# A change to a kernel

A Trainium2 kernel in Tile. Each change is traced through the code before it is run; then its result is given, and at the end why.

## The inputs

From the reference program:

~~~python
D_MODEL = 1024
BATCH = 1
SEQ = 256
DEPTH = 2
N_MIXERS = 2
N_EVEN = (DEPTH + 1) // 2
N_ODD = DEPTH // 2
MLA_HEADS = 16
QK_NOPE = 64
QK_ROPE = 32
V_DIM = 64
Q_LORA = 384
KV_LORA = 256
MLA_IN = Q_LORA + KV_LORA + QK_ROPE
ROPE_THETA = 10000.0
Q_BLOCK = 128
NEG_INF = -1e30
S5_GROUP = 16
S5_GROUPS = D_MODEL // S5_GROUP
S5_STATE = 64
DT_MIN = 0.001
DT_MAX = 0.1
D_FF = 2816
N_EXPERTS = 8
TOP_K = 2
D_FF_EXPERT = 3584
EPS = 1e-6
kernel_name = "hybrid_mla_s5_moe_trunk"
~~~

The reference program's inputs, by name, type and shape:

~~~text
x: float32 [1, 256, 1024]
positions: int32 [1, 256]
mix_norm: float32 [2, 1024]
ffn_norm: float32 [2, 1024]
final_norm: float32 [1024]
mla_w_in: float32 [1, 1024, 672]
mla_q_norm: float32 [1, 384]
mla_w_uq: float32 [1, 384, 1536]
mla_kv_norm: float32 [1, 256]
mla_w_ukv: float32 [1, 256, 2048]
mla_w_o: float32 [1, 1024, 1024]
ffn_w_gate: float32 [1, 1024, 2816]
ffn_w_up: float32 [1, 1024, 2816]
ffn_w_down: float32 [1, 2816, 1024]
s5_w_in: float32 [1, 1024, 1024]
s5_lambda_re: float32 [1, 64, 64]
s5_lambda_im: float32 [1, 64, 64]
s5_log_dt: float32 [1, 64]
s5_b_re: float32 [1, 64, 64, 16]
s5_b_im: float32 [1, 64, 64, 16]
s5_c_re: float32 [1, 64, 16, 64]
s5_c_im: float32 [1, 64, 16, 64]
s5_d: float32 [1, 64, 16]
s5_w_glu: float32 [1, 1024, 2048]
moe_w_router: float32 [1, 1024, 8]
moe_w_gate: float32 [1, 8, 1024, 3584]
moe_w_up: float32 [1, 8, 1024, 3584]
moe_w_down: float32 [1, 8, 3584, 1024]
~~~

## The kernel

This version passes the check below. Parts that the changes do not touch are left out, as marked.

~~~python
import math
from contextlib import ExitStack, nullcontext
import numpy as np
import concourse.bass as bass
import concourse.tile as tile
from concourse import mybir
from concourse._compat import with_exitstack
F32 = mybir.dt.float32
F32R = mybir.dt.float32r
BF16 = mybir.dt.bfloat16
I32 = mybir.dt.int32
AF = mybir.ActivationFunctionType
ALU = mybir.AluOpType
AX = mybir.AxisListType
PSUM = bass.MemoryType.PSUM
P = 128
D = 1024
KB = D // P
TOK = 256
TB = TOK // P
EPS = 1e-6
HEADS = 16
NPAIR = HEADS // 2
QL, KVL, PE = 384, 256, 32
SCALE = 1.0 / math.sqrt(96.0)
DFF = 2816
NFB = DFF // P
CH = 8
NCK = TOK // CH
UNIT = 2048
PRI = 0
STEPS = 1
SIDE = 0
ORDER = "S0 Z1 T-2 A-1 G2 U-1 X-2 P0 H2"
MANP = ""
REACH = 3
STOP0 = "ffn"
STOP1 = "s5"
GATE = 0
NPRE = 1
# ... lines 41 to 44 left out
KEEP = ("M0", "M1", "M2", "M3", "E", "F")
PF = "S1:M0 S3:M1 S5:M2"
YB = 1
XM = 1
NL = 1
KP = 5
QP = 0
RG = 3
KE = 1
VK = 1
WT = 4
LG = 4
OQ = 0
DE = 0
DT = 3
DB = 5
DG = 0
M0 = 7
KVT = 2
WOF = "000000420"
SG = 16
NQ = 3
XE = "vector"
HOLD = 1
PROL = "0:T0 1:T1 2:A0"
AQ = "spspspsp"
KBUF = 3
MANUAL = 0
RING, RING2, LOOK = 4, 2, 2
LOOK2 = 3
NE = 8
FF = 3584
CHUNKS = [[256] + [512] * 6 + [256]] + [[512] * 7] * 7
CAP = 96
CAPS = [96, 64, 96, 96, 64, 96, 96, 64]
RANK = [7, 4, 0, 1, 5, 2, 3, 6]
NPASS = 3
NUNIT = FF * 3 // 256
MAGIC = 12582912.0
# ... lines 84 to 90 left out
SAFE_PI = 3.1415925
C_ID, C_TRI, C_IOTA, C_INVF, C_E8, C_SGN, C_KEY, C_CAP = 0, 128, 256, 384, 400, 408, 410, 418
C_N = 442
G_MIX0, G_FFN0, G_MIX1, G_FFN1, G_Q, G_KV = 0, 8, 16, 24, 32, 35
G_N = 37
class Trunk:
    def __init__(self, ctx, tc, a, out):
        self.tc, self.nc, self.a, self.out = tc, tc.nc, a, out
        pool = lambda name, **k: ctx.enter_context(tc.tile_pool(name=name, **k))
# ... lines 100 to 108 left out
        self.ps = pool("ps", bufs=1, space=PSUM)
    def acc(self, name="acc"):
        return self.ps.tile([P, 512], F32, tag="acc", name=name, bufs=4)
    def gu(self, shape=(P, 512), name="gu"):
        return self.ps.tile(list(shape), F32, tag="gu", name=name, bufs=2)
    def tp(self, shape=(P, 512), name="tp"):
        return self.ps.tile(list(shape), F32, tag="tp", name=name, bufs=2)
    def plan(self):
        a = self.a
        P_ = self.parts = []
        self.marks = {}
        uid = 0
        def unit(src, *parts):
            nonlocal uid
            uid += 1
            return [(uid, src, c0, c1) for c0, c1 in parts]
        two = ((0, 1024), (1024, 2048))
# ... lines 126 to 167 left out
    def early(self, tag):
        u, src, _, _ = self.parts[self.marks["moe"] + 2 * self.nearly]
        self.nearly += 1
        t = self.keep.tile([P, UNIT], F32, tag=tag, name="w")
        self.nc.sync.dma_start(t, src)
        self.units[u] = t
    def fetch(self):
        while self.seen < min(self.cap, self.ahead + self.reach):
            u, src, c0, c1 = self.parts[self.seen]
            if u not in self.units:
# ... lines 178 to 182 left out
                if isinstance(tag, tuple):
                    t = [q.tile([P, UNIT // 2], F32, tag=z, name="w") for z in tag]
                    for i in range(2):
                        self.nc.sync.dma_start(t[i], src[:, i * UNIT // 2:(i + 1) * UNIT // 2])
                else:
                    t = q.tile([P, UNIT], F32, tag=tag, name="w")
# ... lines 189 to 191 left out
    def chosen(self, e, n):
        if e not in self.expert:
            self.expert[e] = self.nc.values_load(self.order[0:1, RANK[e]:RANK[e] + 1], engines=[mybir.EngineType.SP], min_val=0, max_val=NE - 1,
                                                 skip_runtime_bounds_check_because="an index found by max_index among 8 values")
        return self.a["moe_w"][bass.ds(self.expert[e], 1), n].rearrange("a p x -> (a p) x")
    def split(self):
        nc = self.nc
        while self.ahead < min(len(self.parts), self.stop) and self.ahead <= self.pos + self.look:
# ... lines 200 to 204 left out
            hi = sp.tile([P, 1024], F32R, tag="whi", name="whi")
            lo = sp.tile([P, 1024], F32R, tag="wlo", name="wlo")
# ... lines 207 to 212 left out
    def upto(self, key=None):
        self.stop = self.marks[key] + (NPRE2 if key == "s5" else 0) if key else len(self.parts)
        self.split()
    def part(self, n=1):
        self.split()
        self.pos += n
        got = [self.queue.pop(self.pos - n + i) for i in range(n)]
        return got if n > 1 else got[0]
    def raw(self):
        self.ahead = max(self.ahead, self.pos + 1)
        self.fetch()
        u, _, c0, c1 = self.parts[self.pos]
        self.pos += 1
        w = self.units[u]
        return w[c0 // 1024] if isinstance(w, list) else w[:, c0:c1]
    def mm3(self, out, lh, ll, rh, rl, first, last):
        mm = self.nc.tensor.matmul
        mm(out, lhsT=lh, rhs=rh, start=first, stop=False)
        mm(out, lhsT=lh, rhs=rl, start=False, stop=False)
        mm(out, lhsT=ll, rhs=rh, start=False, stop=last)
    def rsqrt(self, ss, name):
        v, n = self.nc.vector, ss.shape[1]
        t = lambda k: self.small.tile([P, n], F32, tag=f"rq{k}{n}", name=f"{name}{k}")
        ms, y, u, w = t("m"), t("y"), t("u"), t("w")
        if ss.shape[2] == 2:
            v.scalar_tensor_tensor(ms, ss[:, :, 0], EPS, ss[:, :, 1], op0=ALU.add, op1=ALU.add)
        else:
            v.tensor_scalar(ms, ss[:, :, 0], EPS, None, op0=ALU.add)
        v.tensor_scalar(y.bitcast(I32), ms.bitcast(I32), -0.5, float(0x5F3759DF), op0=ALU.mult, op1=ALU.add)
        for cubic in (1, 0):
            v.tensor_mul(u, y, y)
            v.tensor_mul(u, u, ms)
            if not cubic:
                v.tensor_scalar(w, u, -0.5, 1.5, op0=ALU.mult, op1=ALU.add)
                v.tensor_mul(y, y, w)
                continue
            v.tensor_scalar(w, u, 0.375, -1.25, op0=ALU.mult, op1=ALU.add)
            v.tensor_mul(w, w, u)
            v.scalar_tensor_tensor(y, w, 1.875, y, op0=ALU.add, op1=ALU.mult)
        return y
    def behind(self, *ins):
        st = ExitStack()
        for i in ins:
            if i is not None:
                st.enter_context(self.tc.issue_after(getattr(i, "ins", i)))
        return st
    def to_T(self, blocks, g, hi, lo, ps=None):
        nc = self.nc
        nb = len(blocks[0])
# ... lines 262 to 276 left out
    def xT(self, name):
        hi = self.act.tile([P, KB, TOK], F32R, tag="xh", name=name + "h")
        lo = self.act.tile([P, KB, TOK], F32R, tag="xl", name=name + "l")
        return hi, lo
    def rms(self, h, name, late=None):
        nc, v = self.nc, self.nc.vector
        ss = self.small.tile([P, TB, 2], F32, tag="ssr", name=name + "ss")
        jk = self.tmp.tile([P, D], F32, tag="xn", name=name + "jk")
        for tb in range(TB):
            for i in range(2):
                s = slice(i * 512, (i + 1) * 512)
                src = h[tb] if isinstance(h, list) else h[:, tb, :]
                with self.behind(late if tb == TB - 1 and i else None):
                    nc.scalar.activation(jk[:, s], src[:, s], AF.Square, scale=1.0 / math.sqrt(D), accum_out=ss[:, tb, i:i + 1])
        return self.rsqrt(ss, name)
    def raw_T(self, h, g, name):
        src = h if isinstance(h, list) else [h[:, tb, :] for tb in range(TB)]
        hi, lo = self.xT(name)
        with self.tc.high_priority(offset=PRI):
            self.to_T([[src[tb][:, i * P:(i + 1) * P] for i in range(KB)] for tb in range(TB)], g, hi, lo)
        return hi, lo
    def norm(self, h, g, name):
        nc, v = self.nc, self.nc.vector
        x = [self.tmp.tile([P, D], F32, tag="xn", name=name + "xn") for _ in range(TB)]
        ss = self.small.tile([P, TB, 2], F32, tag="ssr", name=name + "ss")
        half = [slice(i * 512, (i + 1) * 512) for i in range(2)]
# ... lines 303 to 312 left out
    def sincos(self, pool, ang, out_c, out_s, shape, tag):
        v = self.nc.vector
        for out, off, add in ((out_c, 0.25, math.pi / 2), (out_s, 0.0, 0.0)):
            k = pool.tile(shape, F32, tag=tag + "k", name=tag + "k")
            r = pool.tile(shape, F32, tag=tag + "r", name=tag + "r")
# ... lines 318 to 327 left out
    def exp(self, pool, out, x, shape, tag):
        v = self.nc.vector
        n = lambda i, dt=F32: pool.tile(shape, dt, tag=f"{tag}{i}", name=f"{tag}{i}")
# ... lines 331 to 344 left out
    def consts(self):
        nc, c, a = self.nc, self.const, self.a
        nc.sync.dma_start(self.cst[:, P:], a["cst"][:, P:])
        self.identb = c.tile([P, P], BF16, name="identb")
        nc.gpsimd.tensor_copy(self.identb, self.ident)
        self.maskb = c.tile([P, P], BF16, name="maskb")
        mask = self.tmp.tile([P, P], F32, tag="xn", name="mask")
        nc.sync.dma_start(mask, a["mask"])
        nc.gpsimd.tensor_copy(self.maskb, mask)
    def rope_tables(self):
        nc, c = self.nc, self.const
        pos = c.tile([P, TB], I32, name="pos")
        nc.sync.dma_start(pos, self.a["pos"])
        posf = c.tile([P, TB], F32, name="posf")
        nc.vector.tensor_copy(posf, pos)
        ang = c.tile([P, TB, 16], F32, name="ang")
        for tb in range(TB):
            nc.vector.tensor_scalar(ang[:, tb, :], self.cst[:, C_INVF:C_INVF + 16], posf[:, tb:tb + 1], None, op0=ALU.mult)
        self.cos = c.tile([P, TB, 16], F32, name="cos")
        self.sin = c.tile([P, TB, 16], F32, name="sin")
        self.sincos(self.small, ang, self.cos, self.sin, [P, TB, 16], "rp")
    def rope(self, m, src, nh, cos, sin, outs):
        nc = self.nc
        A = m.tile([P, nh, 2, 16], F32, tag=f"ra{nh}", name="ra")
        B = m.tile([P, nh, 2, 16], F32, tag=f"rb{nh}", name="rb")
        s3 = src.rearrange("p (n f) -> p n f", f=16)
        bc = lambda t: t[:, None, :].to_broadcast([P, 2 * nh, 16])
        nc.vector.tensor_tensor(A.rearrange("p n t f -> p (n t) f"), s3, bc(cos), op=ALU.mult)
        nc.vector.tensor_tensor(B.rearrange("p n t f -> p (n t) f"), s3, bc(sin), op=ALU.mult)
        for o in outs:
            e0, e1 = [nc.gpsimd if nh > 1 and RG >> i & 1 else nc.vector for i in range(2)]
            e0.tensor_tensor(o[:, :, 0, :], A[:, :, 0, :], B[:, :, 1, :], op=ALU.subtract)
            e1.tensor_tensor(o[:, :, 1, :], A[:, :, 1, :], B[:, :, 0, :], op=ALU.add)
    def mla(self):
        with self.tc.tile_pool(name="mla", bufs=1, reuse_waits="tile") as m:
            with self.tc.tile_pool(name="mlat", bufs=1, reuse_waits="tile") as t:
                st = self.mla_proj(m, t)
            with self.tc.tile_pool(name="mlap", bufs=1, reuse_waits="tile") as t:
                return self.mla_attend(m, t, *st)
    def mla_proj(self, m, t):
        nc, a = self.nc, self.a
        x1 = self.act.tile([P, TB, D], F32, tag="h1", name="x0")
        x = [x1[:, i, :] for i in range(TB)]
        self.cst = self.const.tile([P, C_N], F32, name="cst")
        self.prm = self.const.tile([P, G_N], F32, name="prm")
        nc.sync.dma_start(self.cst[:, 0:P], a["cst"][:, 0:P])
        for tb in range(TB):
# ... lines 392 to 394 left out
        self.ident = self.cst[:, C_ID:C_ID + P]
# ... lines 396 to 411 left out
        knh = m.tile([P, NPAIR, 2, TOK], F32R, name="knh")
        knl = m.tile([P, NPAIR, 2, TOK], F32R, name="knl")
        kph = m.tile([P, 4, TOK], F32R, name="kph")
        kpl = m.tile([P, 4, TOK], F32R, name="kpl")
# ... lines 416 to 421 left out
        for tb in range(TB):
            q = t.tile([P, QL], F32, tag="cq", name="cq", bufs=2)
            k = t.tile([P, KVL + PE], F32, tag="ckv", name="ckv", bufs=2)
# ... lines 425 to 428 left out
        cqh = t.tile([P, 3, TOK], F32R, name="cqh")
        cql = t.tile([P, 3, TOK], F32R, name="cql")
        self.to_T(cq, G_Q, cqh, cql)
        ss = self.small.tile([P, 2 * TB], F32, tag="ss2", name="ss2")
        jk = t.tile([P, QL], F32, tag="jk", name="jk", bufs=1)
        gq = self.behind(self.t_act, self.t_dve) if M0 & 4 else ExitStack()
        for tb, (q, k) in enumerate(raw):
# ... lines 436 to 438 left out
        sq = m.tile([P, TB], F32, name="sq")
        nc.vector.tensor_scalar(sq, r[:, 0:TB], SCALE, None, op0=ALU.mult)
        ckv, kpe = [], []
        for tb, (q, k) in enumerate(raw):
            nc.vector.tensor_scalar(k[:, :KVL], k[:, :KVL], r[:, TB + tb:TB + tb + 1], None, op0=ALU.mult)
            ckv.append([k[:, i * P:(i + 1) * P] for i in range(2)])
            kp = t.tile([P, 4, 2, 16], F32, tag="kp", name="kp", bufs=2)
# ... lines 446 to 449 left out
        qnh = m.tile([P, NPAIR, TOK], F32R, name="qnh")
        qnl = m.tile([P, NPAIR, TOK], F32R, name="qnl")
        qph = m.tile([P, 4, TOK], F32R, name="qph")
        qpl = m.tile([P, 4, TOK], F32R, name="qpl")
        pn = [self.acc("pqn") for _ in range(4)]
        pq = [self.gu(name="pqp") for _ in range(TB)]
        for kb in range(3):
            if kb == KVT:
                kvh = t.tile([P, 2, TOK], F32R, name="kvh")
                kvl = t.tile([P, 2, TOK], F32R, name="kvl")
# ... lines 460 to 478 left out
        for tb in range(TB):
            o = t.tile([P, HEADS, 2, 16], F32, tag="qp", name="qp", bufs=2)
# ... lines 481 to 486 left out
        vh = m.tile([P, TB, NPAIR, 3, 64], F32R, name="vh")
        vl = m.tile([P, TB, NPAIR, 3, 64], F32R, name="vl")
# ... lines 489 to 524 left out
    def mla_attend(self, m, t, sq, qnh, qnl, qph, qpl, knh, knl, kph, kpl, vh, vl):
        nc, a = self.nc, self.a
        h1 = self.act.tile([P, TB, D], F32, tag="h1", name="h1")
        nc.sync.dma_start(h1, a["xp"])
        oh, ol = self.xT("oT")
        def scores(pr):
            pool = self.acc if pr % 2 else self.gu
            S = [pool(name="S") for _ in range(TB)]
# ... lines 533 to 540 left out
            nm = self.small.tile([P, TB, 2], F32, tag="nm", name="nm", bufs=3)
            rs = self.small.tile([P, 2, TB], F32, tag="rsum", name="rsum", bufs=3)
            p = t.tile([P, 2, 3 * P], F32, tag="p", name="p", bufs=2)
# ... lines 544 to 554 left out
            rr = self.small.tile([P, 2, TB], F32, tag="rr", name="rr", bufs=3)
# ... lines 556 to 560 left out
        def p_T(p):
            pt = self.tp(name="pT")
            for i in range(3):
                nc.tensor.transpose(pt[:, i * P:(i + 1) * P], p[:, i * P:(i + 1) * P], self.ident)
            th = t.tile([P, 3 * P], F32R, tag="pth", name="pth", bufs=4)
            tl = t.tile([P, 3 * P], F32R, tag="ptl", name="ptl", bufs=4)
            nc.scalar.copy(th, pt[:, :3 * P])
            nc.vector.tensor_sub(tl, pt[:, :3 * P], th.bitcast(F32))
            return th, tl
# ... lines 570 to 588 left out
        def wo_mm(n, pr, tb, w):
            ts, s = slice(tb * P, (tb + 1) * P), slice((pr % 2) * 512, (pr % 2 + 1) * 512)
            self.mm3(po[n][tb], oh[:, pr, ts], ol[:, pr, ts], w[0][:, s], w[1][:, s], pr == 0, pr == NPAIR - 1)
            if pr == NPAIR - 1:
                hs = h1[:, tb, n * 512:(n + 1) * 512]
                self.h_dve = nc.vector.tensor_tensor(hs, hs, po[n][tb], op=ALU.add)
        def wo_part(n, pr):
            if pr == 0:
                po[n] = [self.acc("po") for _ in range(TB)]
            if pr % 2 == 0:
                self.wo = self.part()
            for tb in range(TB):
                wo_mm(n, pr, tb, self.wo)
# ... lines 602 to 623 left out
    def ffn(self, h, f, side):
# ... lines 625 to 634 left out
        def gate_up(fb):
# ... lines 636 to 643 left out
            sl = f.tile([P, TOK], F32, tag="sl", name="sl", bufs=2)
            nc.scalar.activation(sl, pg[:, 0, :], AF.Silu)
            nc.vector.tensor_mul(sl, sl, pg[:, 1, :])
            th = f.tile([P, TOK], F32R, tag="th", name="th", bufs=3)
            tl = f.tile([P, TOK], F32R, tag="tl", name="tl", bufs=3)
# ... lines 649 to 651 left out
        def down_part(fb):
            wh, wl = self.part()
            th, tl = hT.pop(fb)
            for tb in range(TB):
                ts = slice(tb * P, (tb + 1) * P)
                for n in range(2):
                    s = slice(n * 512, (n + 1) * 512)
                    self.mm3(po[tb][n], th[:, ts], tl[:, ts], wh[:, s], wl[:, s], fb == 0, fb == NFB - 1)
# ... lines 660 to 670 left out
        for tb in range(TB):
# ... lines 672 to 674 left out
    def cmul(self, pool, outs, x, y, shape, tag):
        v = self.nc.vector
        t = [pool.tile(shape, F32, tag=f"{tag}{i}", name=f"{tag}{i}") for i in range(2)]
        v.tensor_tensor(t[0], x[0], y[0], op=ALU.mult)
        v.tensor_tensor(t[1], x[1], y[1], op=ALU.mult)
        v.tensor_tensor(outs[0], t[0], t[1], op=ALU.subtract)
        t = [pool.tile(shape, F32, tag=f"{tag}{i}", name=f"{tag}{i}") for i in range(2)]
        v.tensor_tensor(t[0], x[0], y[1], op=ALU.mult)
        v.tensor_tensor(t[1], x[1], y[0], op=ALU.mult)
        v.tensor_tensor(outs[1], t[0], t[1], op=ALU.add)
    def s5_tables(self, m, t):
        nc, a, v = self.nc, self.a, self.nc.vector
        G = 64
        inp = (self.tmp.tile([P, 3, G], F32, tag="xn", name="s5p") if GATE else t.tile([P, 3, G], F32, name="s5p"))
        nc.sync.dma_start(inp, a["s5p"])
        sgn = self.cst[:, C_SGN + 1:C_SGN + 2]
        n = lambda nm: t.tile([P, G], F32, tag="z_" + nm, name="z_" + nm)
# ... lines 692 to 702 left out
        self.pr = m.tile([P, 9, G], F32, name="pr")
        self.pi = m.tile([P, 9, G], F32, name="pi")
        self.m8 = m.tile([P, G], F32, name="m8")
# ... lines 706 to 723 left out
        g = t.tile([P, 2, G], F32, name="gri")
# ... lines 725 to 739 left out
        H = (t.tile([P, 8, G], F32, name="Hr"), t.tile([P, 8, G], F32, name="Hi"))
        gb = [g[:, i:i + 1, :].to_broadcast([P, 8, G]) for i in range(2)]
        self.Bt = m.tile([P, 2, G], F32, name="Bt")
# ... lines 743 to 748 left out
        E = self.keep.tile([P, G, NCK], F32, tag="E", name="E")
        F = self.keep.tile([P, G, NCK], F32, tag="F", name="F")
# ... lines 751 to 754 left out
        for i in range(7):
            q = (t.tile([P, G], F32, tag="rc", name="rc", bufs=2), t.tile([P, G], F32, tag="rs", name="rs", bufs=2))
# ... lines 757 to 772 left out
        self.M = [self.keep.tile([P, 16, P], F32, tag=f"M{i}", name=f"M{i}") for i in range(4)]
        for b in range(8):
            gs = slice(b * 8, b * 8 + 8)
            B = t.tile([P, 2, 8, 16], F32, tag="Bb", name="Bb", bufs=2)
            nc.sync.dma_start(B, a["s5bc"][b][:, 2:4])
            mt = [t.tile([P, 8, 8, 16], F32, tag=f"mt{i}", name=f"mt{i}") for i in range(2)]
# ... lines 779 to 789 left out
    def s5(self, h, m, t):
        nc, a, v = self.nc, self.a, self.nc.vector
        mm = nc.tensor.matmul
# ... lines 793 to 797 left out
        ut = t.tile([P, TB, D], F32, name="ut")
# ... lines 799 to 801 left out
        def alt(shape, name):
            flip[0] ^= 1
            return (self.gu, self.tp)[flip[0]](shape, name)
        def tables(b):
            gs = slice(b * 8, b * 8 + 8)
            bc = t.tile([P, 4, 8, 16], F32, tag="bc", name="bc", bufs=2)
            nc.sync.dma_start(bc, a["s5bc"][b])
            DD[b] = t.tile([16, 8, 16], F32, tag="dd", name="dd", bufs=2)
            nc.sync.dma_start(DD[b], a["s5_dd"][:, gs])
            cp = t.tile([P, 8, 9, 16], F32, tag="cp", name="cp", bufs=KBUF)
            ct = t.tile([P, 8, 9, 16], F32, tag="t16", name="ct", bufs=2)
# ... lines 813 to 816 left out
            bt = [t.tile([P, 8, 16], F32, tag=f"bt{i}", name=f"bt{i}") for i in range(2)]
# ... lines 818 to 820 left out
            m8 = t.tile([P, 8, NCK], F32, tag="m8b", name="m8b", bufs=2)
# ... lines 822 to 824 left out
        def local(b):
            cp, bt = CP[b], BT.pop(b)
            kk = t.tile([16, 8, P], F32, tag="t16", name="kk", bufs=2)
            tt = T[b] = t.tile([P, 8, P], F32, tag="tt", name="tt", bufs=KBUF)
# ... lines 829 to 841 left out
        def rot(src, E, F, name):
            t1 = t.tile([P, 8 * NCK], F32, tag="t1", name=name + "1", bufs=2)
            t2 = t.tile([P, 8 * NCK], F32, tag="t2", name=name + "2", bufs=2)
            v.tensor_tensor(t1, src, E, op=ALU.mult)
            v.tensor_tensor(t2[0:64], src[64:P], F[64:P], op=ALU.mult)
            v.tensor_tensor(t2[64:P], src[0:64], F[0:64], op=ALU.mult)
            return t1, t2
        def chunks(b):
            X = XS[b] = self.tmp.tile([NCK, CH, 16, 8], F32, tag="xn", name="X")
            for j in range(CH):
                tb, jj = divmod(j, CH // TB)
                nc.scalar.dma_start(X[:, CH - 1 - j].rearrange("c h g -> c (h g)"), ut[jj * NCK:(jj + 1) * NCK, tb, b * P:(b + 1) * P])
        def chunkT(b):
            X = XS.pop(b)
            pu = alt((P, 8, NCK), name="pU")
            for g in range(8):
                nc.tensor.transpose(pu[:, g, :], X[:, :, :, g].rearrange("c j h -> c (j h)"), self.ident[0:NCK, 0:NCK])
            U[b] = t.tile([P, 8, NCK], F32, tag="U", name="U", bufs=2)
            nc.scalar.copy(U[b], pu)
        def states(b):
            gs = slice(b * 8, b * 8 + 8)
            u = U[b]
            S = alt((P, 8, NCK), name="pS")
# ... lines 865 to 867 left out
            E, F = fl(self.E[:, gs, :]), fl(self.F[:, gs, :])
            t1, t2 = rot(fl(S), E, F, "ri")
            v.tensor_tensor(t1, t1, t2, op=ALU.add)
            z = t.tile([P, 8 * NCK], F32, tag="z", name="z", bufs=1)
            v.tensor_tensor_scan(z, fl(M8.pop(b)), t1, 0.0, op0=ALU.mult, op1=ALU.add)
            t1, t2 = rot(z, E, F, "ro")
            w = t.tile([P, 8, NCK], F32, tag="W", name="W", bufs=2)
# ... lines 875 to 878 left out
        def output(b):
            u, w, cp, tt = U[b], W[b], CP[b], T[b]
            py = Y[b] = alt((P, 2, P), name="py")
            for q in range(2):
                for i in range(4):
                    g = 2 * i + q
                    mm(py[32 * i:32 * i + 32, q, :], lhsT=u[:, g, :], rhs=tt[:, g, :], start=True, stop=False)
                for i in range(4):
                    g = 2 * i + q
                    mm(py[32 * i:32 * i + 32, q, :], lhsT=w[:, g, :], rhs=cp[:, g, 1:9, :].rearrange("p d h -> p (d h)"),
                       start=False, stop=True)
        def gelu(b):
            py = Y.pop(b)
            yd = t.tile([P, CH, NCK], F32, tag="yd", name="yd", bufs=2)
            v.transpose(yd, py.rearrange("p q (j h) -> p j q h", j=CH))
            yd = yd.rearrange("p j c -> p (j c)")
            nc.scalar.activation(yd, yd, AF.Gelu_apprx_tanh)
            nc.scalar.copy(gh[:, b, :], yd)
            v.tensor_sub(gl[:, b, :], yd, gh[:, b, :].bitcast(F32))
        pz = {}
        def glu(nh, b, tbs=(0, 1)):
            if b == 0 and 0 in tbs:
                pz[nh] = [[self.acc("pz") for _ in range(2)] for _ in range(TB)]
            if 0 in tbs:
                self.wg = self.part()
            wh, wl = self.wg
            for tb in tbs:
                ts = slice(tb * P, (tb + 1) * P)
                for i in range(2):
                    s = slice(i * 512, (i + 1) * 512)
                    self.mm3(pz[nh][tb][i], gh[:, b, ts], gl[:, b, ts], wh[:, s], wl[:, s], b == 0, b == KB - 1)
        def glu_out(nh):
            for tb in range(TB):
                sg = self.tmp.tile([P, 512], F32, tag="xn", name="sg")
                nc.scalar.activation(sg, pz[nh][tb][1], AF.Sigmoid)
                v.tensor_mul(sg, sg, pz[nh][tb][0])
                hs = h[:, tb, nh * 512:(nh + 1) * 512]
                v.tensor_add(hs, hs, sg)
        steps = dict(T=tables, A=local, X=chunks, U=chunkT, S=states, P=output, Z=gelu, G=lambda b: glu(0, b, (0,)), H=lambda b: glu(0, b, (1,)))
        pq = {}
        def quarter(q, us, pools=None):
            if 0 in us:
                pq[q] = [p(name="pq") for p in pools] if pools else [self.acc("pq") for _ in range(TB)]
            for u in us:
                wh, wl = self.part()
                for tb in range(TB):
                    ts = slice(tb * P, (tb + 1) * P)
                    for i in range(2):
                        b = 2 * u + i
                        s = slice(i * 512, (i + 1) * 512)
                        self.mm3(pq[q][tb], gh[:, b, ts], gl[:, b, ts], wh[:, s], wl[:, s], b == 0, b == KB - 1)
        def quarter_out(q):
            for tb in range(TB):
                sg = self.tmp.tile([P, 256], F32, tag="xn", name="sg")
                nc.scalar.activation(sg, pq[q][tb][:, 256:512], AF.Sigmoid)
                v.tensor_mul(sg, sg, pq[q][tb][:, 0:256])
                hs = h[:, tb, 512 + q * 256:768 + q * 256]
                v.tensor_add(hs, hs, sg)
# ... lines 937 to 940 left out
        def run(w, k):
            if 0 <= k < 8 and (w, k) not in done:
                done.add((w, k))
                steps[w](k)
                for e, tag in pf:
                    if e == f"{w}{k}":
                        self.early(tag)
# ... lines 948 to 971 left out
        def rest(piece):
            quarter(0, range(NQ, 4))
            quarter_out(0)
            quarter(1, range(RB0))
            piece(0)
            quarter(1, range(RB0, RB1))
            piece(1)
            quarter(1, range(RB1, 4))
            quarter_out(1)
            piece(2)
        return rest
    def route(self, h, m, rest):
        nc, a, v = self.nc, self.a, self.nc.vector
        mm = nc.tensor.matmul
        one = lambda shape, nm, dt=F32: m.tile(shape, dt, name=nm)
# ... lines 987 to 989 left out
        ws = one([P, KB, 2 * NE], "ws", F32R)
        nc.scalar.copy(ws[:, :, 0:NE], w3)
        v.tensor_tensor(ws[:, :, NE:2 * NE], w3, ws[:, :, 0:NE].bitcast(F32), op=ALU.subtract)
        ones = self.identb
        nc.gpsimd.memset(ones, 1.0)
        fold = one([2 * NE, NE], "fold")
        v.tensor_add(fold, self.ident[0:2 * NE, 0:NE], self.ident[0:2 * NE, NE:2 * NE])
        tri = self.maskb
        nc.gpsimd.tensor_copy(tri, self.cst[:, C_TRI:C_TRI + P])
        self.gbuf = [m.tile([P, KB, 2, P], F32R, tag=n, name=n) for n in ("gh", "gl")]
        xh, xl = self.x3 = [z.rearrange("p k a t -> p k (a t)") for z in self.gbuf]
        plg = self.gu((2 * NE, TOK), name="plg")
        last = {}
        def half(i):
            blocks = ((0, 2), (4,), (6,))[i]
            for b0 in blocks:
                pt = self.tp((P, 2, TOK), name="ptT")
                for tb in range(TB):
                    for k in range(2):
                        nc.tensor.transpose(pt[:, k, tb * P:(tb + 1) * P], h[:, tb, (b0 + k) * P:(b0 + k + 1) * P], self.ident)
                for k in range(2):
                    fb = b0 + k
# ... lines 1012 to 1014 left out
            for kb in range(blocks[0], blocks[-1] + 2):
                mm(plg, lhsT=ws[:, kb, :], rhs=xh[:, kb, :], start=kb == 0, stop=False)
                mm(plg, lhsT=ws[:, kb, :], rhs=xl[:, kb, :], start=False, stop=kb == KB - 1)
        rest(half)
        lo16 = self.tmp.tile([2 * NE, TOK], F32, tag="xn", name="lo16")
        last["c"] = v.tensor_copy(lo16, plg)
        lg = self.gu((P, TB, NE), name="lg")
        for tb in range(TB):
            mm(lg[:, tb, :], lhsT=lo16[:, tb * P:(tb + 1) * P], rhs=fold, start=tb == 0, stop=tb == TB - 1)
        self.xnh = self.act.tile([P, TB, D], F32R, tag="xh", name="xnh")
        self.xnl = self.act.tile([P, TB, D], F32R, tag="xl", name="xnl")
        self.r3 = one([P, TB], "r3")
        v.tensor_copy(self.r3, self.rms(h, "n3"))
        for i in range(2):
            s = slice(i * 512, (i + 1) * 512)
            for tb in range(TB):
                rt = self.r3[:, tb:tb + 1]
                with self.behind(last["a"]):
                    nc.scalar.activation(self.xnh[:, tb, s], h[:, tb, s], AF.Copy, scale=rt)
                with self.behind(last["d"]):
                    v.scalar_tensor_tensor(self.xnl[:, tb, s], h[:, tb, s], rt, self.xnh[:, tb, s].bitcast(F32),
                                           op0=ALU.mult, op1=ALU.subtract)
        self.comb = one([P, TB, NE], "comb")
        e8 = self.cst[:, C_E8:C_E8 + NE]
        mx = one([P, TB, 8], "mx")
        ix = one([P, TB, 8], "ix", mybir.dt.uint32)
# ... lines 1041 to 1043 left out
        for tb in range(TB):
            v.max(out=mx[:, tb, :], in_=lgs[:, tb, :])
        for tb in range(TB):
# ... lines 1047 to 1050 left out
        def hot(row):
            v.tensor_tensor(oh, row[:, None, None, :].to_broadcast([P, TB, 2, NE]),
                            fx[:, :, 0:2, None].to_broadcast([P, TB, 2, NE]), op=ALU.is_equal)
            v.tensor_add(mb, oh[:, :, 0, :], oh[:, :, 1, :])
        def total(out):
            mm(out, lhsT=ones, rhs=mb[:, 0, :], start=True, stop=False)
            mm(out, lhsT=ones, rhs=mb[:, 1, :], start=False, stop=True)
        hot(e8)
        pc = self.tp(name="pcnt")[:, 0:NE]
        total(pc)
        key = one([P, NE], "key")
        kmx = one([P, NE], "kmx")
        self.order = one([P, NE], "order", mybir.dt.uint32)
        v.tensor_tensor(key, pc, self.cst[:, C_KEY:C_KEY + NE], op=ALU.add)
        v.max(out=kmx, in_=key)
        v.max_index(out=self.order, in_max=kmx, in_values=key)
# ... lines 1067 to 1070 left out
        pp = self.gu(name="ppos")[:, 0:3 * NE].rearrange("p (b e) -> p b e", b=3)
        mm(pp[:, 0, :], lhsT=tri, rhs=mb[:, 0, :], start=True, stop=True)
        mm(pp[:, 1, :], lhsT=ones, rhs=mb[:, 0, :], start=True, stop=False)
        mm(pp[:, 1, :], lhsT=tri, rhs=mb[:, 1, :], start=False, stop=True)
        total(pp[:, 2, :])
        caps = self.cst[:, C_CAP:C_CAP + 3 * NE].rearrange("p (i e) -> p i e", e=NE)
        self.slot = one([P, NPASS, TB, NE], "slot")
        v.scalar_tensor_tensor(self.slot[:, 0], pp[:, 0:2, :], 1.0, mb, op0=ALU.add, op1=ALU.mult)
        self.top = mx, oh
        for i in range(1, NPASS):
            v.tensor_tensor(self.slot[:, i], self.slot[:, 0], caps[:, i, None, :].to_broadcast([P, TB, NE]), op=ALU.subtract)
        over = one([P, 2, NE], "over")
        v.tensor_tensor(over, pp[:, 2, None, :].to_broadcast([P, 2, NE]), caps[:, 1:3], op=ALU.subtract)
        cnt = one([P, 2], "cnt")
        v.tensor_reduce(cnt, over, op=ALU.max, axis=AX.X)
        self.cnt = one([P, 2], "cnti", I32)
        v.tensor_scalar(self.cnt, cnt, float(TOK), None, op0=ALU.add)
    def gates(self, m):
# ... lines 1089 to 1091 left out
        d = m.tile([P, 4, TB], F32, name="gt")
# ... lines 1093 to 1098 left out
        for tb in range(TB):
            v.tensor_scalar(oh[:, tb, 0, :], oh[:, tb, 0, :], d[:, 2, tb:tb + 1], None, op0=ALU.mult)
            v.scalar_tensor_tensor(self.comb[:, tb, :], oh[:, tb, 1, :], d[:, 3, tb:tb + 1], oh[:, tb, 0, :], op0=ALU.mult, op1=ALU.add)
    def experts(self, h, m, half):
        nc, a, v = self.nc, self.a, self.nc.vector
        mm = nc.tensor.matmul
        gath, hT, y = {}, {}, {}
        sel = {}
        if half == 0:
            self.xg = [m.tile([P, KB, 2, CAP], F32, name=f"xg{i}") for i in range(2)]
        xg = self.xg
        def choose(e):
            S = sel[e] = m.tile([P, TB, 2, CAP], F32R, tag="S", name="S")
            for tb in range(TB):
                self.s_dve = v.tensor_tensor(S[:, tb], self.cst[:, None, C_IOTA:C_IOTA + CAP].to_broadcast([P, 2, CAP]),
                                             self.slot[:, half, tb, e:e + 2, None].to_broadcast([P, 2, CAP]), op=ALU.is_equal)
        def gather(e, q):
            S = sel[e].rearrange("p t a b -> p t (a b)")
            x = xg[e // 2 % 2]
            pt = self.tp((P, 2, 2 * P), name="pgt")
            for i in range(2):
                fs = slice((q + i) * P, (q + i + 1) * P)
                n = 0
                for z in (self.xnh, self.xnl):
                    for tb in range(TB):
                        mm(pt[:, i, 0:2 * CAP], lhsT=z[:, tb, fs], rhs=S[:, tb, :], start=n == 0, stop=n == 3)
                        n += 1
            for i in range(2):
                gc = self.prm[:, G_FFN1 + q + i:G_FFN1 + q + i + 1]
                src = pt[:, i, 0:2 * CAP].rearrange("p (a b) -> p a b", a=2)
                self.g_act = nc.scalar.activation(x[:, q + i], src, AF.Copy, scale=gc)
        def back(e):
            S = sel[e]
            pt = self.tp((CAP, 2, TOK), name="pST")
            for k in range(2):
                for tb in range(TB):
                    nc.tensor.transpose(pt[:, k, tb * P:(tb + 1) * P], S[:, tb, k, :].bitcast(F32), self.ident)
            ST = m.tile([CAP, 2, TOK], F32R, tag="ST", name="ST", bufs=2)
            nc.scalar.copy(ST, pt)
            for k in range(2):
                gath[e + k] = ST[:, k]
        def quads(ps, t, lhsT, rhs, first, last, nt):
            w = rhs.shape[2] * rhs.shape[3]
            for q in range(4):
                mm(ps[t // 2][32 * q:32 * q + 32, t % 2, 0:w], lhsT=lhsT, rhs=rhs[:, q], start=first and t % 2 == 0, stop=last and (t % 2 == 1 or t == nt - 1))
        def up(e, c):
            x = xg[e // 2 % 2][:, :, e % 2]
            w = CHUNKS[e][c]
            k = w // 4
            nt = CAPS[e] // 32
            nxt = e + 1 if c == len(CHUNKS[e]) - 1 and e % 2 == 1 and e + 1 < NE else None
            if nxt:
                choose(nxt)
            ps = [self.acc(n).rearrange("p (t x) -> p t x", t=2) for n in ("pg", "pu")[:nt - 1]]
            per = 512 // w
            for kb in range(KB):
# ... lines 1155 to 1158 left out
                for t in range(nt):
                    quads(ps, t, x[:, kb, 32 * t:32 * t + 32], rhs, kb == 0, kb == KB - 1, nt)
                first = (half, e, c) == (0, 0, 1)
                if first and kb == DE:
                    dense_out()
                if first and kb == DT:
                    dense_turn()
                if first and kb == DB:
                    back(0)
                if kb == 5 and (half, e, c) == (0, 0, 4):
                    with self.behind(self.silu):
                        self.gates(m)
                if nxt and kb % 2:
                    gather(nxt, kb - 1)
            sl = self.tmp.tile([P, nt, k], F32, tag="xn", name="sl")
            for b in range(nt - 1):
                ts = slice(2 * b, min(nt, 2 * b + 2))
                src = ps[b][:, 0:ts.stop - ts.start]
                self.silu = nc.scalar.activation(sl[:, ts], src[:, :, 0:k], AF.Silu)
                v.tensor_tensor(sl[:, ts], src[:, :, k:2 * k], sl[:, ts], op=ALU.mult)
            th = hT[e, c] = m.tile([P, nt, w // P, 32], F32, tag="th", name="th", bufs=2)
# ... lines 1180 to 1182 left out
        def dense(h):
            xh, xl = self.x3
            pa = [self.acc("pa") for _ in range(TB)]
            for kb in range(KB):
                if kb % 2 == 0:
# ... lines 1188 to 1195 left out
        def dense_out():
            pa = self.pa
            z = self.dn = self.tmp.tile([P, TB, 2, 256], F32R, tag="xn", name="z")
            sg = self.tmp.tile([P, TB, 256], F32, tag="xn", name="dsl")
            for tb in range(TB):
                sl, rt = sg[:, tb], self.r3[:, tb:tb + 1]
                nc.scalar.activation(sl, pa[tb][:, 0:256], AF.Silu, scale=rt)
                v.scalar_tensor_tensor(sl, pa[tb][:, 256:512], rt, sl, op0=ALU.mult, op1=ALU.mult)
                sl = sl.rearrange("p (q i x) -> p q i x", q=4, i=2)
                zz = [z[:, tb, n].rearrange("p (i q x) -> p q i x", q=4, i=2) for n in range(2)]
                nc.scalar.copy(zz[0], sl)
                v.tensor_sub(zz[1], sl, zz[0].bitcast(F32))
        def dense_turn():
            S = sel[0].rearrange("p t a b -> p t (a b)")
            th = m.tile([P, 3, 2, 32], F32, tag="th", name="th", bufs=2)
            pt = self.tp((P, 2, 2 * P), name="pdT")
            for i in range(2):
                n = 0
                for tb in range(TB):
                    for z in range(2):
                        mm(pt[:, i, 0:2 * CAP], lhsT=self.dn[:, tb, z, i * P:(i + 1) * P], rhs=S[:, tb, :], start=n == 0, stop=n == 3)
                        n += 1
            for i in range(2):
                nc.scalar.copy(th[:, :, i, :], pt[:, i, 0:CAP].rearrange("p (t x) -> p t x", t=3))
            hT[0, 0] = th
        def piece(e, th, w, fb, p, first, last):
            nt = CAPS[e] // 32
            for q in range(4):
                t, c = ((q, p) if q < 3 else (p, 3)) if nt == 3 else (q % 2, 2 * p + q // 2)
                b, i = (p // 2, p % 2) if nt == 3 else (p, 0)
                mm(y[e][b][32 * q:32 * q + 32, i, :], lhsT=th[:, t, fb], rhs=w[:, c * 256:(c + 1) * 256],
                   start=first and i == 0, stop=last and (nt == 2 or p > 0))
        def down(e, c):
            th = hT.pop((e, c))
            if c == 0:
                y[e] = [self.gu((P, 2, 256), name="py") for _ in range(2)]
            nfb, fin = CHUNKS[e][c] // P, c == len(CHUNKS[e]) - 1
            if fin and e == NE - 1 and NL:
                fs = final_start()
                w = [self.raw() for _ in range(nfb)]
                for p in range(CAPS[e] // 32):
                    for fb in range(nfb):
                        piece(e, th, w[fb], fb, p, False, fb == nfb - 1)
                    if p or CAPS[e] == 64:
                        halves.append(copy_y(e, len(halves)))
                return final(fs)
            for fb in range(nfb):
                w = self.raw()
                for p in range(CAPS[e] // 32):
                    piece(e, th, w, fb, p, c == 0 and fb == 0, fin and fb == nfb - 1)
        def copy_y(e, n):
            cap = CAPS[e]
            yy = self.tmp.tile([cap, 2, 512], F32R, tag="xn", name="yy")
            if cap == 96 and n == 0:
                src = y[e][0][0:cap].rearrange("p a x -> p (a x)")
            else:
                src = m.tile([cap, 512], F32, tag="y1", name="y1")
            if cap == 64:
                nc.scalar.copy(src[:, 0:256], y[e][n][0:64, 0])
                v.tensor_copy(src[:, 256:512], y[e][n][64:P, 0])
            elif n:
                y0, y1 = y[e]
                nc.scalar.copy(src[:, 0:256], y1[0:cap, 0])
                for t in range(3):
                    (v.tensor_copy, nc.scalar.copy)[t % 2](src[32 * t:32 * t + 32, 256:512], (y0, y1)[t // 2][cap:P, t % 2])
            nc.scalar.copy(yy[:, 0], src)
            self.y_dve = v.tensor_sub(yy[:, 1], src, yy[:, 0].bitcast(F32))
            return yy
        def add(e, n, yy, tb):
            ps = self.tp(name="psc")
            for z in range(2):
                mm(ps, lhsT=gath[e][0:CAPS[e], tb * P:(tb + 1) * P], rhs=yy[:, z], start=z == 0, stop=z == 1)
            s = slice(n * 512, (n + 1) * 512)
            v.scalar_tensor_tensor(h[:, tb, s], ps, self.comb[:, tb, e:e + 1], h[:, tb, s], op0=ALU.mult, op1=ALU.add)
        def scatter(e):
            for n in range(2):
                yy = copy_y(e, n)
                for tb in range(TB):
                    add(e, n, yy, tb)
        halves = []
        def spare(name):
            while isinstance(self.rings[self.nunit % len(self.rings)][1], tuple):
                self.nunit += 1
            q, tag = self.rings[self.nunit % len(self.rings)]
            self.nunit += 1
            return q.tile([P, UNIT], F32, tag=tag, name=name)
        def final_start():
            gF = spare("gF")[:, 0:D]
            nc.sync.dma_start(gF, a["gF"].to_broadcast([P, D]))
            x = spare("fx").rearrange("p (t d) -> p t d", t=TB)
            jk = spare("fjk").rearrange("p (t d) -> p t d", t=TB)
            return gF, x, jk
        def final(fs):
            gF, x, jk = fs
            ss = self.small.tile([P, TB, 2], F32, tag="ssr", name="fss")
            for n in range(2):
                s = slice(n * 512, (n + 1) * 512)
                for tb in range(TB):
                    with self.behind(self.y_dve if YB else None):
                        add(NE - 1, n, halves[n], tb)
                    nc.scalar.activation(jk[:, tb, s], h[:, tb, s], AF.Square, scale=1.0 / math.sqrt(D), accum_out=ss[:, tb, n:n + 1])
                (nc.gpsimd, v)[n if XM else 1].tensor_mul(x[:, 1, s], h[:, 1, s], gF[:, s])
            r = self.rsqrt(ss, "nf")
            v.scalar_tensor_tensor(x[:, 0], h[:, 0, :], r[:, 0:1], gF, op0=ALU.mult, op1=ALU.mult)
            nc.scalar.activation(x[:, 1], x[:, 1], AF.Copy, scale=r[:, 1:2])
            dst = self.out.rearrange("(c t j) d -> j c t d", t=TB, j=CH // TB)
            for j in range(CH // TB):
                (nc.sync, (nc.scalar, nc.gpsimd)[OQ])[j % 2].dma_start(dst[j], x[j * NCK:(j + 1) * NCK])
        seq = [(e, c) for e in range(NE) for c in range(len(CHUNKS[e]))]
        choose(0)
        if half == 0:
            self.stop = self.marks["moe"] + 4
            self.split()
            dense(h)
            i = self.nunit % len(self.rings)
            self.rings = self.rings[i:] + self.rings[:i] + [(m, "gh"), (m, "gl")] + [(q, ("whi", "wlo")) for q in self.sps]
            self.nunit = 0
# ... lines 1313 to 1316 left out
        for i, (e, c) in enumerate(seq):
            if i or half:
                up(e, c)
            if i:
                down(*seq[i - 1])
                if seq[i - 1][1] == len(CHUNKS[seq[i - 1][0]]) - 1:
                    scatter(seq[i - 1][0])
        down(*seq[-1])
    def moe(self, h, m, rest):
        self.route(h, m, rest)
        self.experts(h, m, 0)
        def again(i):
            n = self.nc.values_load(self.cnt[0:1, i - 1:i], min_val=0, max_val=2 * TOK)
            with self.tc.If(n > TOK):
                self.plan_moe()
                self.cap = len(self.parts)
                self.experts(h, m, i)
                if i + 1 < NPASS:
                    again(i + 1)
        again(1)
@with_exitstack
def trunk_kernel(ctx: ExitStack, tc: tile.TileContext, a, out, stage=9):
# ... lines 1339 to 1346 left out
    t.keep = ctx.enter_context(tc.tile_pool(name="keep", bufs=1, reuse_waits="tile"))
    with tc.tile_pool(name="s5m", bufs=1, reuse_waits="tile") as sm:
        with tc.tile_pool(name="ffn", bufs=1, reuse_waits="tile") as f:
# ... lines 1350 to 1356 left out
        with tc.tile_pool(name="s5t", bufs=1, reuse_waits="tile") as f:
            rest = t.s5(h, sm, f)
    with tc.tile_pool(name="moe", bufs=1, reuse_waits="tile") as m, \
            tc.tile_pool(name="sp2", bufs=max(1, LOOK2 - LOOK), reuse_waits="tile") as s2, \
            tc.tile_pool(name="ring2", bufs=RING2, reuse_waits="tile") as r2:
# ... lines 1362 to 1365 left out
        t.nunit = t.nearly
        t.cap = len(t.parts)
        if stage == 3:
            rest(lambda *a: None)
# ... lines 1370 to 1372 left out
def pack(inputs):
# ... lines 1374 to 1380 left out
    o["pos"] = c(f("positions").reshape(TB, P).T)
    cst = np.zeros((P, C_N), np.float32)
    i = np.arange(P)
    cst[:, C_ID:C_ID + P] = np.eye(P)
    o["mask"] = np.where(i[None, :] > i[:, None], -1e30, 0.0).astype(np.float32)
    cst[:, C_TRI:C_TRI + P] = i[:, None] < i[None, :]
    cst[:, C_IOTA:C_IOTA + P] = i[None, :] + 1
    cst[:, C_INVF:C_INVF + 16] = (np.float32(10000.0) ** (-np.arange(0, 32, 2, dtype=np.float32) / np.float32(32))).astype(np.float32)
    cst[:, C_E8:C_E8 + 8] = np.arange(8)
    cst[:, C_KEY:C_KEY + NE] = -np.arange(NE) / 16.0
    cst[:, C_KEY] = -2 * TOK
    cst[:, C_CAP:C_CAP + 3 * NE] = (np.arange(3)[:, None] * np.array(CAPS)).reshape(-1)
    cst[:, C_SGN] = np.where(i < 64, 1.0, -1.0)
    cst[:, C_SGN + 1] = np.where(i < 64, -1.0, 1.0)
    o["cst"] = cst
    col = lambda v: v.reshape(-1, P).T
    o["prm"] = c(np.concatenate([col(f("mix_norm")[0]), col(f("ffn_norm")[0]), col(f("mix_norm")[1]), col(f("ffn_norm")[1]),
# ... lines 1398 to 1408 left out
    two = lambda u, v: np.concatenate([u, v], axis=0)
# ... lines 1410 to 1443 left out
def kernel(**inputs):
# ... lines 1445 to 1449 left out
    for name, v in pack(inputs).items():
        arrays[f"in_{name}"] = v
        args[name] = nc.dram_tensor(f"in_{name}", v.shape, mybir.dt.from_np(v.dtype), kind="ExternalInput").ap()
    out = nc.dram_tensor("out_0", (TOK, D), F32, kind="ExternalOutput").ap()
# ... lines 1454 to 1458 left out
~~~

## The check

Each version is built for the chip and then run in the instruction-level simulator with its race detector on. The run must end, and the outputs must be finite and agree with the reference within bounds. A version can fail by a data race, a semaphore race, a deadlock, NaN or inf, wrong values, a read of memory that it has not written, or a refusal by the build. The simulator fills memory that was never written with NaN and refuses most reads of bytes that still belong to an earlier tile. Tile gives a tile its slot at its first write; tiles of one tag take their slots in the order in which the code first writes them, while other ready work may be reordered; a deadlock over slots is found when the kernel is built. The race detector takes semaphore waits and drains, with what follows from them, as order. Queue order serves between TensorE's matmuls and transposes, except in the row-tile case below; on another engine it does not order a compute instruction's write after an earlier compute instruction's read, whatever the distance. It also counts as data races, when nothing orders them, two engines on one PSUM bank and 32-partition quadrant, reads included; two matmuls from different row tiles of one tiling mode into one bank and quadrant; and two Pool instructions in which different Q7 cores both read or both write the same 16 partitions, the cores being counted from each operand's start partition. A wait on an engine's compute instruction covers its earlier compute instructions. Most reads of SBUF or PSUM bytes last written under another tensor's name are refused, padding included.

## Change 1, to the kernel above

~~~diff
--- before.py
+++ after.py
@@ -1112,6 +1112,11 @@
             for tb in range(TB):
                 self.s_dve = v.tensor_tensor(S[:, tb], self.cst[:, None, C_IOTA:C_IOTA + CAP].to_broadcast([P, 2, CAP]),
                                              self.slot[:, half, tb, e:e + 2, None].to_broadcast([P, 2, CAP]), op=ALU.is_equal)
+            if e == NE - 2:
+                S = sel[NE] = m.tile([P, TB, 2, 64], F32, tag="S2", name="S2")
+                for tb in range(TB):
+                    v.tensor_tensor(S[:, tb], self.cst[:, None, C_IOTA:C_IOTA + 64].to_broadcast([P, 2, 64]),
+                                    self.slot[:, half, tb, None, NE - 1:NE].to_broadcast([P, 2, 64]), op=ALU.is_equal)
         def gather(e, q):
             S = sel[e].rearrange("p t a b -> p t (a b)")
             x = xg[e // 2 % 2]
@@ -1137,6 +1142,12 @@
             nc.scalar.copy(ST, pt)
             for k in range(2):
                 gath[e + k] = ST[:, k]
+            if e == NE - 2:
+                pt = self.tp((P, TOK), name="pS2")
+                for tb in range(TB):
+                    nc.tensor.transpose(pt[:, tb * P:(tb + 1) * P], sel[NE][:, tb].rearrange("p a b -> p (a b)"), self.ident)
+                gath[NE] = m.tile([P, TOK], F32, tag="ST2", name="ST2")
+                nc.scalar.copy(gath[NE], pt)
         def quads(ps, t, lhsT, rhs, first, last, nt):
             w = rhs.shape[2] * rhs.shape[3]
             for q in range(4):
@@ -1236,8 +1247,10 @@
                 for p in range(CAPS[e] // 32):
                     for fb in range(nfb):
                         piece(e, th, w[fb], fb, p, False, fb == nfb - 1)
-                    if p or CAPS[e] == 64:
-                        halves.append(copy_y(e, len(halves)))
+                    if p == 0:
+                        yd = m.tile([P, 2, 256], F32, tag="y1", name="yd")
+                    (nc.scalar.copy, v.tensor_copy)[p](yd[:, p], y[e][p][:, 0])
+                    halves.append(yd[:, p])
                 return final(fs)
             for fb in range(nfb):
                 w = self.raw()
@@ -1290,9 +1303,13 @@
             ss = self.small.tile([P, TB, 2], F32, tag="ssr", name="fss")
             for n in range(2):
                 s = slice(n * 512, (n + 1) * 512)
+                ps = [self.acc("psc") for _ in range(TB)]
                 for tb in range(TB):
-                    with self.behind(self.y_dve if YB else None):
-                        add(NE - 1, n, halves[n], tb)
+                    for z in range(2):
+                        mm(ps[tb][:, z * 256:(z + 1) * 256], lhsT=gath[NE][64 * z:64 * z + 64, tb * P:(tb + 1) * P],
+                           rhs=halves[n][64 * z:64 * z + 64], start=True, stop=True)
+                for tb in range(TB):
+                    v.scalar_tensor_tensor(h[:, tb, s], ps[tb], self.comb[:, tb, NE - 1:NE], h[:, tb, s], op0=ALU.mult, op1=ALU.add)
                     nc.scalar.activation(jk[:, tb, s], h[:, tb, s], AF.Square, scale=1.0 / math.sqrt(D), accum_out=ss[:, tb, n:n + 1])
                 (nc.gpsimd, v)[n if XM else 1].tensor_mul(x[:, 1, s], h[:, 1, s], gF[:, s])
             r = self.rsqrt(ss, "nf")
~~~

### Trace

1. The hunks, in order.
- `choose`: for `e == NE - 2` (e = 6) adds `sel[8]`, tile `S2`, [128, 2, 2, 64] fp32, written by VectorE from `cst` and `slot[:, half, tb, None, 7:8]`.
- `back`: for e = 6 adds a `tp` PSUM tile `pS2` [128, 256], two transposes, and a ScalarE copy into `ST2` [128, 256] fp32, held as `gath[8]`.
- `down`: in the last chunk of expert 7, replaces `copy_y` by a tile `yd` [128, 2, 256] fp32 under tag `y1`, filled from `y[7][p][:, 0]`.
- `final`: removes `add` and its `behind(self.y_dve)`; adds two `acc` tiles `psc` per n, four matmuls with K = 64, and the combine as a separate loop.

2. `choose(6)`: is it reached, and are the operands written? `nxt = e + 1` holds for odd e at the last chunk, so `up(5, 6)` calls `choose(6)`. The index `None, 7:8` gives [128, 1, 1], broadcast to [128, 2, 64]. Both copies a = 0, 1 receive the same one-hot row: iota 1..64 against the slot of expert 7. `CAPS[7] = 64`, so 64 columns cover its capacity. `slot` is written in `route` for all three passes. Both inputs start at partition 0. `S2` is written whole over tb = 0, 1. The rebinding of `S` leaves `sel[6]` untouched, and that closes this hunk.

3. `back(6)`: the printed code shows only `back(0)`; the calls for later pairs sit in lines left out, and the passing `scatter(6)` needs `gath[6]`, which only `back(6)` sets. The input `sel[8][:, tb]` flattens to [128 tokens, 128], column a·64 + s. The transpose gives [128, 128] at columns tb·128, fp32 in and fp32 out. `pS2` takes 1 KiB of one bank, all 128 partitions, and both halves are written before `nc.scalar.copy` reads it. `ST2` then holds slot s on partitions s and 64 + s. The tag `tp` has two slots: `pST` and `pS2` are each released by their own ScalarE copy, which waits on nothing later, so no cycle forms here.

4. `down(7, 6)`: `nfb = 4`, `CAPS[7] // 32 = 2`, so p = 0, 1. In `piece` with nt = 2: t = q % 2, c = 2p + q // 2, b = p, i = 0. For p = 0, q = 0..3 write `y[7][0]` partitions 0-31 (t0, c0), 32-63 (t1, c0), 64-95 (t0, c1), 96-127 (t1, c1). So partitions 0-63 hold slots 0-63 for columns 512p..512p+255, and partitions 64-127 hold the same slots for the next 256 columns. `y[e][p][:, 0]` is written on all 128 partitions. ScalarE reads `y[7][0]`, VectorE reads `y[7][1]`: two live `gu` tiles, hence two banks, and the two readers do not meet.

5. Tag `y1`: is the slot free and large enough? The earlier tile is [cap, 512] fp32, 2048 bytes a partition; `yd` is 2·256·4 = 2048 bytes. The order in the main loop is `up(7, 0)`, `down(6, 6)`, `scatter(6)`, so the last `y1` tile of `copy_y(6, 1)` has its readers issued long before `down(7, 6)`. `yd[:, 0]` and `yd[:, 1]` are both written under the name `yd` before `final` reads them. No stale read and no slot cycle.

6. Arithmetic of `final`: for n, tb, z the product is `ST2[64z:64z+64, tb·128:...]ᵀ · yd[64z:64z+64, n]`, output [128 tokens, 256] at columns 256z of `ps[tb]`. From step 4 that is model columns 512n + 256z onward, which matches `s`. Both operands are fp32 and start at the same partition, 0 or 64. Does the second `start=True` harm the first half? The Trainium skill, page "PSUM — Partial Sum Buffer", states that the first-matmul flag clears written-bits and leaves data alone; z = 0 is a closed group and is not accumulated onto again, so its 256 columns survive. Values agree with the old path.

7. The `acc` tag has four slots; `final` takes two per n, four in all. The last `pg` tile of `up(7, 6)` is released by its Silu and multiply. The n = 1 tiles need at most the release of earlier tiles, whose readers are the combine instructions on VectorE. No cycle.

8. Neighbours on TensorE in `final`. For n = 0, tb = 0:
- z = 0: operands on partitions 0-63, output `ps[0][:, 0:256]`, bytes 0-1023 of the bank, partitions 0-127.
- z = 1: operands on partitions 64-127, output `ps[0][:, 256:512]`, bytes 1024-2047 of the same bank, partitions 0-127.
The Trainium skill, page "TensorE: Matmul & The Clock Gate", states that the row of the tile position follows the start partition of `lhsT` and `rhs`, and that matmuls in distinct row groups run concurrently. So z = 0 is row tile 0 and z = 1 is row tile 64 of one mode, K = 64, M = 128. The tile `acc` is [128, 512] fp32, exactly one bank, and both matmuls write all four quadrants.

9. Does anything order the two? They are issued back to back in `for z in range(2)`, with no wait, drain or other engine's instruction between them. Tile leaves two TensorE instructions on one bank to queue order. The check accepts queue order on TensorE except in the row-tile case, and names two matmuls from different row tiles of one tiling mode into one bank and quadrant, when nothing orders them, as a data race. The PSUM page of the skill says the same of the chip: different row tiles may not use one bank at the same time, and software must synchronise them. The old `add` used `gath[e][0:CAPS[e]]`, row tile 0 for both z, so the pair is new. It recurs for (n, tb) = (0, 1), (1, 0), (1, 1), and lies in pass `half == 0`, which always runs.

10. Remaining places. The removed `behind(self.y_dve)` was an issue-order edge only; the data dependencies on `yd`, `h` and `ps` are tracked by Tile. The combine reads one PSUM input, `ps[tb]`, fully written, with `comb[:, tb, 7:8]` as pointer scalar. SBUF grows by 1024 bytes for `S2` and 1024 for `ST2`; the total cannot be formed, since the pools of `__init__` and `trunk_kernel` are partly left out.

11. Weighing. Shapes, dtypes, slots and values close in steps 2 to 7. The fault of steps 8 and 9 stands on every schedule: two row tiles write one PSUM bank in the same quadrants with queue order alone. A refusal for space would come earlier, but nothing printed supports it and the growth is 2 KiB. The forecast is a data race at the z = 0 and z = 1 matmuls into `ps[0]` in `final`.

Verdict before the run: it fails with a data race (chance of passing: 6 in 100).

### Result

The version failed with a data race.

~~~text
PsumBankConflict: PSUM bank conflict (core 0): PE WRITE(psc_14198) and the earlier PE WRITE(psc_14198) both use PSUM bank 4, partitions 0-31, and nothing orders them: the earlier instruction is PE instruction #10049 and engine PE is only synchronized with PE instructions through #10040. PSUM collision: two Tensor Engine matmuls from different row tiles (stationary operands at SBUF partitions 0 and 64, tiling mode 64x128) write the same PSUM bank quadrant (partitions 0-127 and 0-127) without ordering. The PE array runs different row tiles of one tiling mode concurrently; on trn2 this is NRT error 1004 (PSUM_COLLISION) at 4 or more fp32 columns per matmul and silently wrong sums at 1-2 columns.
Prior Instruction I-14200 :  PE Matmult wait:S[Activation_49]>=558 out=[dt.float32@psc_14198_set:[[512, 128], [1, 256]]] in=[dt.float32@yd_14178_set:[[512, 64], [1, 256]], dt.float32@ST2_12031_set:[[256, 64], [1, 128]]] start_tensor_calc=True stop_tensor_calc=True tile_size=(64, 128) tile_position=(0, 0) 
Current Instruction I-14201 :  PE Matmult out=[dt.float32@psc_14198_set+256:[[512, 128], [1, 256]]] in=[dt.float32@yd_14178_set+32768:[[512, 64], [1, 256]], dt.float32@ST2_12031_set+16384:[[256, 64], [1, 128]]] start_tensor_calc=True stop_tensor_calc=True tile_size=(64, 128) tile_position=(64, 0)  update:S[PE_49]+=2
~~~

## Trying a fix

Steps 8 and 9 found this: I-14200 and I-14201 are `z = 0` and `z = 1`, row tiles 0 and 64, both into `psc_14198`, bank 4, with PE synchronized only through #10040. Each row tile needs its own bank, so `ps` must be indexed by `z`, its columns by `tb`.

~~~diff
--- before.py
+++ after.py
@@ -1307,8 +1307,10 @@
                 for tb in range(TB):
                     for z in range(2):
-                        mm(ps[tb][:, z * 256:(z + 1) * 256], lhsT=gath[NE][64 * z:64 * z + 64, tb * P:(tb + 1) * P],
+                        mm(ps[z][:, tb * 256:(tb + 1) * 256], lhsT=gath[NE][64 * z:64 * z + 64, tb * P:(tb + 1) * P],
                            rhs=halves[n][64 * z:64 * z + 64], start=True, stop=True)
                 for tb in range(TB):
-                    v.scalar_tensor_tensor(h[:, tb, s], ps[tb], self.comb[:, tb, NE - 1:NE], h[:, tb, s], op0=ALU.mult, op1=ALU.add)
+                    for z in range(2):
+                        hs = h[:, tb, n * 512 + z * 256:n * 512 + (z + 1) * 256]
+                        v.scalar_tensor_tensor(hs, ps[z][:, tb * 256:(tb + 1) * 256], self.comb[:, tb, NE - 1:NE], hs, op0=ALU.mult, op1=ALU.add)
                     nc.scalar.activation(jk[:, tb, s], h[:, tb, s], AF.Square, scale=1.0 / math.sqrt(D), accum_out=ss[:, tb, n:n + 1])
                 (nc.gpsimd, v)[n if XM else 1].tensor_mul(x[:, 1, s], h[:, 1, s], gF[:, s])
~~~

Each `psc` bank now receives matmuls of one row tile only, so queue order serves between its two writes. The second `start=True` leaves the first half's closed data intact. The `acc` count stays at four tiles and no space is added. The combine becomes two VectorE instructions per `tb`, each with one PSUM input, and together they cover the same columns. The remaining risk is a fault elsewhere in the change that the race hid, which seems small. Chance of passing: 90 in 100.

The patched version passed the check.

The run confirms that one `acc` tile per row tile closes the race and that no second fault that the check sees lay behind it; the patched version was not run on a chip. A bank for each row tile is one way and not the only one: two row tiles may write one bank in turn where a wait orders them. The patch cures the fault and keeps the K = 64 products of the change. It gives up the single combine per `tb`: the combine of `tb = 0` now reads banks that the matmuls of `tb = 1` also write.

## Why change 1 failed

The rule stands in the check and in the Trainium skill, page "PSUM — Partial Sum Buffer": different row tiles of one tiling mode must not write one bank and quadrant unsynchronised. A chip would be harmed by the failing version: the page gives error 1004 from 4 fp32 columns per matmul, and these write 256.

The trace in hindsight. Steps 8 and 9 decided it and hold. Step 7 reaches the right end by a false ground: `final` takes four `acc` tiles and the tag has four slots, so the n = 1 tiles need not wait for the combine. Two slots that held `pg` tiles of `up`, read by the Silu and the multiply, are left for them.

The result settles the doubt of steps 10 and 11: the build found room for the 2048 added bytes a partition. I-14200 reads `yd_14178_set` and `ST2_12031_set` without an offset, which is n = 0 and tb = 0, so the pair is the one that step 11 named. Step 3 rested on a left-out call of `back(6)`; `ST2_12031` in the message shows that it ran. The value claims of steps 4 and 6 are supported by the patched version, which keeps those operands and passes. The recurrences in step 9 were not shown by a run, since the message names one pair.

To carry over. When a change slices matmul operands at different start partitions (here 0 and 64), check that no two unordered matmuls from different row tiles of one tiling mode write one PSUM bank and quadrant. A PSUM tile for each row tile secures this, or a wait between the two; queue order and disjoint columns of one bank do not.
